# A change to a kernel

A Trainium2 kernel in raw Bass. Each change is traced through the code before it is run; then its result is given, and at the end why.

## The inputs

From the reference program:

~~~python
D_MODEL = 1024
BATCH = 1
SEQ = 256
DEPTH = 2
CTX_LEN = 256
GRID_W = 64
N_EVEN = (DEPTH + 1) // 2
N_ODD = DEPTH // 2
EPS = 1e-6
NEG_INF = -1e30
ATT_HEADS = 8
ATT_KV_HEADS = 2
ATT_GROUP = ATT_HEADS // ATT_KV_HEADS
ATT_HEAD_DIM = 64
WINDOW = 128
ATT_BLOCK = 128
ROPE_BASE = 10000.0
DN_HEADS = 8
DN_HEAD_DIM = 64
DN_WIDTH = DN_HEADS * DN_HEAD_DIM
DN_CONV = 5
DN_CHUNK = 64
HYB_SPLITS = (ATT_HEADS * ATT_HEAD_DIM, ATT_KV_HEADS * ATT_HEAD_DIM, ATT_KV_HEADS * ATT_HEAD_DIM,
              3 * DN_WIDTH, DN_WIDTH, 2 * DN_HEADS, 2 * DN_HEADS)
HYB_IN = sum(HYB_SPLITS)
HYB_MIX = ATT_HEADS * ATT_HEAD_DIM + DN_WIDTH
SSM_D_INNER = 2 * D_MODEL
SSM_HEAD_DIM = 64
SSM_HEADS = SSM_D_INNER // SSM_HEAD_DIM
SSM_GROUPS = 4
SSM_STATE = 128
SSM_CONV = 5
SSM_CHUNK = 128
SSM_CONV_DIM = SSM_D_INNER + 2 * SSM_GROUPS * SSM_STATE
SSM_SPLITS = (SSM_D_INNER, SSM_CONV_DIM, 2 * SSM_HEADS)
SSM_IN = sum(SSM_SPLITS)
FFN_DIM = 2816
FFN_CONV = 3
f32 = jnp.float32
~~~

The reference program's inputs, by name, type and shape:

~~~text
x: float32 [1, 256, 1024]
c: float32 [1, 1024]
ctx: float32 [1, 256, 1024]
c_ctx: float32 [1024]
mod_w: float32 [2, 1024, 6144]
mod_b: float32 [2, 6144]
norm_mix_g: float32 [2, 1024]
norm_ffn_g: float32 [2, 1024]
ffn_up: float32 [2, 1024, 5632]
ffn_conv: float32 [2, 3, 5632]
ffn_down: float32 [2, 2816, 1024]
hyb_w_in: float32 [1, 1024, 2848]
hyb_w_out: float32 [1, 1024, 1024]
att_sink: float32 [1, 8]
dn_conv: float32 [1, 5, 1536]
dn_a_log: float32 [1, 2, 8]
dn_dt_bias: float32 [1, 2, 8]
dn_norm_g: float32 [1, 64]
ssm_w_in: float32 [1, 1024, 5184]
ssm_conv: float32 [1, 5, 3072]
ssm_a_log: float32 [1, 2, 32]
ssm_dt_bias: float32 [1, 2, 32]
ssm_d: float32 [1, 32]
ssm_norm_g: float32 [1, 2048]
ssm_w_out: float32 [1, 2048, 1024]
final_g: float32 [1024]
~~~

## The kernel

This version passes the check below. Parts that the changes do not touch are left out, as marked.

~~~python
from contextlib import ExitStack
import numpy as np
import concourse.bass as bass
from concourse import mybir
ALU = mybir.AluOpType
ACT = mybir.ActivationFunctionType
AXX = mybir.AxisListType.X
F32 = mybir.dt.float32
F32R = mybir.dt.float32r
P = 128
D = 1024
KD = D // P
LC = 256
LL = 256
T = LC + LL
# ... lines 16 to 18 left out
AH, AKV, HD = 8, 2, 64
# ... lines 20 to 22 left out
DNC = 64
# ... lines 24 to 53 left out
def constants():
# ... lines 55 to 64 left out
    tok = np.arange(LL)
# ... lines 66 to 80 left out
    row = np.zeros((P, 8 * P))
# ... lines 82 to 84 left out
        for par in range(2):
# ... lines 86 to 102 left out
        self.sem, self.base = sem, 0
    def at(self, n):
        return self.base + n
    def end(self, n):
        self.base += n
class Chain:
    def __init__(self, sem):
        self.sem, self.n = sem, 0
    def link(self, eng, ins):
        self.n += 1
        ins.then_inc(self.sem, 1)
        eng.wait_ge(self.sem, self.n)
class Stream:
# ... lines 116 to 119 left out
    def add(self, kind, parts):
# ... lines 121 to 128 left out
def hyb_loads(k, w):
# ... lines 130 to 132 left out
    for a in range(2):
        parts = []
        for j in range(2):
            for par in range(2):
                c0 = (4 * par + 2 * a + j) * HD
# ... lines 138 to 140 left out
    for c0 in range(AH * HD, C_BA, 2 * P):
# ... lines 142 to 144 left out
def col_loads(k, w, c0, c1, width=2 * P):
# ... lines 146 to 166 left out
        for par in range(2):
# ... lines 168 to 180 left out
def issue_loads(k, sp, upto):
    s = k.stream
    upto = min(upto, len(s.plan))
    while s.issued < upto:
        g = s.issued
        kind, n, parts = s.plan[g]
        if g >= 2:
            was, m, _ = s.plan[g - 2]
            if was == "split":
                sp.wait_ge(k.hi_done.sem, m + 1)
                sp.wait_ge(k.lo_done.sem, m + 1)
            else:
                sp.wait_ge(k.mod_used.sem, m + 1)
        for part in parts:
# ... lines 195 to 202 left out
            sp.dma_start(dst, src).then_inc(s.landed[g % 2], 16)
# ... lines 204 to 213 left out
def split_lo(k, dve, g, width=None):
# ... lines 215 to 218 left out
    lo = view(k, k.wlo[:, n % 2, :], width)
    dve.tensor_tensor(lo, raw, hi.bitcast(F32), ALU.subtract).then_inc(k.lo_done.sem, 1)
# ... lines 221 to 224 left out
def stage_setup(k, a):
    nc = k.nc
    with ExitStack() as st:
        xtok = st.enter_context(nc.sbuf_tensor("xtok", [P, T // P, D], F32))
        rows = st.enter_context(nc.sbuf_tensor("rows", [P, len(ROWS), P], F32))
        src = {
            "norm_mix_g": a["norm_mix_g"], "norm_ffn_g": a["norm_ffn_g"], "final_g": a["final_g"],
# ... lines 232 to 238 stand in the diff
            return x.rearrange("(r n) -> r n", n=P)
        ffn_rows = flat(a["ffn_conv"])
        block = st.enter_context(nc.Block())
        @block.sync
        def _(sp):
            for t in range(T // P):
                s = a["ctx"] if t < 2 else a["x"]
                sp.dma_start(xtok[:, t, :], s[0, (t % 2) * P:(t % 2) * P + P, :]).then_inc(k.s_in, 16)
            issue_loads(k, sp, 2)
        @block.gpsimd
        def _(pool):
            pool.memset(k.condpad[:, :, :], 0.0).then_inc(k.s_set, 1)
            pool.memset(k.ones[:, :], 1.0).then_inc(k.s_set, 1)
            pool.memset(k.eps[:, :], EPS).then_inc(k.s_set, 1)
            pool.memset(k.one1[:, :], 1.0).then_inc(k.s_set, 1)
        @block.scalar
        def _(act):
            act.dma_start(k.base[:, :], a["k_base"]).then_inc(k.s_rows, 16)
            n = 1
            for t, parts in enumerate(ROWS):
                at = 0
                for name, cnt in parts:
# ... lines 261 to 263 left out
                    elif name == "dn_norm_g":
                        for h in range(2):
                            act.dma_start(rows[at:at + 1, t, h * HD:h * HD + HD], a["dn_norm_g"]).then_inc(k.s_rows, 16)
# ... lines 267 to 288 left out
        def _(pe):
# ... lines 290 to 301 left out
            pe.matmul(k.pb[6][:, 0:AH + SH], k.ones[0:1, :], k.sinkrow[0:1, :], start=True, stop=True).then_inc(k.s_turn.sem, 1)
# ... lines 303 to 320 left out
def mod_products(k, pe, m):
    g, half = divmod(m, 2)
    load = k.mod_load[m]
    await_load(k, pe, load)
    if half == 0 and g > 0:
        pe.wait_ge(k.mod_out, g)
    w = k.stream.raw[:, load % 2, :].rearrange("p (k n) -> p k n", k=4)
    for j in range(4):
        mm = pe.matmul(k.pb[7][32 * j:32 * j + 32, :], k.condpad[:, 4 * half + j, :], w[:, j, :],
                       start=(half == 0), stop=(half == 1))
    mm.then_inc(k.mod_used.sem, 1)
def mod_row(k, act, g):
    act.wait_ge(k.mod_used.sem, 2 * g + 2)
    act.activation(k.modrow[:, :], k.pb[7][:, :], ACT.Copy).then_inc(k.mod_rowed, 1)
def mod_turn(k, pe, g):
    pe.wait_ge(k.mod_rowed, g + 1)
    for j in range(4):
        mm = pe.matmul(k.pb[7][:, 2 * j:2 * j + 2], k.modrow[:, j * P:j * P + P], k.pick, start=True, stop=True)
    mm.then_inc(k.mod_turned, 1)
def mod_bias(k, dve, g):
    layer, i = divmod(g, 12)
    dve.wait_ge(k.mod_turned, g + 1)
    at = COL[f"mod_b{layer}"] + 4 * i
    b = k.par[:, at:at + 4].rearrange("p (m s) -> p m s", s=1).to_broadcast([P, 4, 2])
    mod = k.mod[:, layer, 4 * i:4 * i + 4, :]
    dve.tensor_tensor(mod, k.pb[7][:, 0:8].rearrange("p (m s) -> p m s", s=2), b, ALU.add).then_inc(k.mod_out, 1)
    part = i // 2
    if part in (1, 4):
        which = part // 3
        dve.wait_ge(k.mod_out, g + 1)
# ... lines 351 to 379 stand in the diff
    with ExitStack() as st:
        sq = st.enter_context(nc.sbuf_tensor(f"sq_{layer}{which}", [P, 2, n], F32))
        acc = st.enter_context(nc.sbuf_tensor(f"ssq_{layer}{which}", [P, n], F32))
        rstd = st.enter_context(nc.sbuf_tensor(f"rstd_{layer}{which}", [P, n], F32))
        xn = st.enter_context(nc.sbuf_tensor(f"xn_{layer}{which}", [P, 2, n], F32))
        h = sq
# ... lines 386 to 399 stand in the diff
                    act.wait_ge(lo_done.sem, lo_done.at(c - 1))
                for i, s in enumerate(segs):
                    w = slice(s * LC - t0, s * LC - t0 + LC)
                    sh = k.mod[:, layer, (3 * which) * KD + c, s:s + 1]
                    ins = act.activation(h[:, c % 2, w], xn[:, c % 2, w], ACT.Identity, bias=sh,
                                         scale=k.gain[:, layer, which, c, s:s + 1])
                ins.then_inc(h_done.sem, 1)
                act.wait_ge(h_done.sem, h_done.at(c + 1))
# ... lines 408 to 415 stand in the diff
                dve.wait_ge(sq_done.sem, sq_done.at(c + 1))
                if c == 0:
                    dve.tensor_copy(acc[:, :], sq[:, 0, :]).then_inc(acc_done.sem, 1)
# ... lines 419 to 426 stand in the diff
                        dve.wait_ge(h_done.sem, h_done.at(c - 1))
                    dve.tensor_tensor(xn[:, c % 2, :], k.xT[:, c, t0:T], rstd[:, :], ALU.mult).then_inc(xn_done.sem, 1)
                if c >= 1:
                    dve.wait_ge(hi_done.sem, hi_done.at(c))
                    dve.tensor_tensor(lT[:, c - 1, :], h[:, (c - 1) % 2, :], hT[:, c - 1, :].bitcast(F32),
# ... lines 432 to 437 left out
        mm = pe.matmul(out, wh, xh, start=(start and n == 0), stop=False)
# ... lines 439 to 441 left out
        mm = pe.matmul(out, wl, xh, start=False, stop=(stop and n == last))
    return mm
def conv_taps(k, dve, acc, bank, w, taps, n_seg):
# ... lines 445 to 447 left out
    order = [j for j in range(taps) if j != half]
    for n, j in enumerate(order):
# ... lines 450 to 452 left out
        ins = dve.scalar_tensor_tensor(out=ao, in0=bo, scalar=w(j), in1=ao, op0=ALU.mult, op1=ALU.add)
# ... lines 454 to 456 left out
def stage_hyb_in(k, g0, hT, lT, qkvT, zT, ba, attq):
    nc = k.nc
    n_slots = 12
    with ExitStack() as st:
        acc = st.enter_context(nc.sbuf_tensor("conv_acc", [P, 4, T], F32))
# ... lines 462 to 478 left out
        block = st.enter_context(nc.Block())
# ... lines 480 to 482 left out
        def _(sp):
            issue_loads(k, sp, g0 + n_slots + 2)
# ... lines 485 to 502 left out
        def _(act):
            split_hi(k, act, g0)
            def silu(i):
                act.wait_ge(out_done.sem, out_done.at(i + 1))
                act.activation(qkvT[:, chunks[i][4], :], acc[:, conv_n[i] % 4, :], ACT.Silu).then_inc(silu_done.sem, 1)
            for i, (s, m, w, kind, c) in enumerate(chunks):
                if m == 0 and s + 1 < n_slots:
                    split_hi(k, act, g0 + s + 1, 48 if s + 1 == n_slots - 1 else None)
                if kind == "conv":
# ... lines 512 to 514 left out
                    act.activation(acc[:, conv_n[i] % 4, :], k.pb[i % 4][:, :], ACT.Copy, scale=taps(c)(2)).then_inc(seed_done.sem, 1)
# ... lines 516 to 518 left out
        def _(dve):
            split_lo(k, dve, g0)
            for i, (s, m, w, kind, c) in enumerate(chunks):
                if m == 0 and s + 1 < n_slots:
                    split_lo(k, dve, g0 + s + 1, 48 if s + 1 == n_slots - 1 else None)
                if kind == "conv":
                    dve.wait_ge(seed_done.sem, seed_done.at(conv_n[i] + 1))
                    ins = conv_taps(k, dve, acc[:, conv_n[i] % 4, :], k.pb[i % 4][:, :], taps(c), 5, 2)
                else:
                    dve.wait_ge(mm_done.sem, mm_done.at(i + 1))
                    ins = dve.tensor_copy(c, k.pb[i % 4][0:w, :])
# ... lines 530 to 536 stand in the diff
    kt = 2 * n_slots
    with ExitStack() as st:
        mm_done, out_done = k.tallies["row"]
        block = st.enter_context(nc.Block())
        @block.sync
        def _(sp):
            issue_loads(k, sp, g0 + n_slots + 2)
# ... lines 544 to 566 left out
        def _(act):
            for s in range(n_slots):
                split_hi(k, act, g0 + s)
        @block.vector
        def _(dve):
            for s in range(n_slots):
                split_lo(k, dve, g0 + s)
            for m in range(KD):
                dve.wait_ge(mm_done.sem, mm_done.at(m + 1))
                for s in segs:
                    w = slice(s * LC, s * LC + LC)
                    pw = slice(s * LC - t0, s * LC - t0 + LC)
                    ins = dve.scalar_tensor_tensor(out=k.xT[:, m, w], in0=k.pb[m][:, pw],
                                                   scalar=k.mod[:, layer, gate * KD + m, s:s + 1],
                                                   in1=k.xT[:, m, w], op0=ALU.mult, op1=ALU.add)
                ins.then_inc(out_done.sem, 1)
    mm_done.end(KD)
    out_done.end(KD)
def stage_ffn_up(k, layer, g0, t0, hT, lT, gh, gl):
# ... lines 586 to 588 left out
    with ExitStack() as st:
        acc = st.enter_context(nc.sbuf_tensor(f"ffn_acc{layer}", [P, 4, n], F32))
        mm_done, seed_done, conv_done, silu_done, prod_done, gh_done, gl_done = k.tallies["up"]
        block = st.enter_context(nc.Block())
# ... lines 593 to 597 left out
        def _(sp):
            issue_loads(k, sp, g0 + KF + 2)
# ... lines 600 to 617 left out
        def _(act):
            split_hi(k, act, g0)
            def gate(s):
# ... lines 621 to 623 left out
            def hi(s):
                act.wait_ge(prod_done.sem, prod_done.at(s + 1))
                act.activation(gh[:, s, :], acc[:, (2 * s) % 4, :], ACT.Copy).then_inc(gh_done.sem, 1)
            for s in range(KF):
# ... lines 628 to 634 left out
                for m in range(2):
                    i = 2 * s + m
                    act.wait_ge(mm_done.sem, mm_done.at(i + 1))
                    act.activation(acc[:, i % 4, :], k.pb[i % 4][:, 0:n], ACT.Copy, scale=taps(i)(1)).then_inc(seed_done.sem, 1)
# ... lines 639 to 642 left out
        def _(dve):
            split_lo(k, dve, g0)
            def prod(s):
                a, b = acc[:, (2 * s) % 4, :], acc[:, (2 * s + 1) % 4, :]
                dve.wait_ge(silu_done.sem, silu_done.at(s + 1))
                dve.tensor_tensor(a, a, b, ALU.mult).then_inc(prod_done.sem, 1)
            def lo(s):
                dve.wait_ge(gh_done.sem, gh_done.at(s + 1))
                dve.tensor_tensor(gl[:, s, :], acc[:, (2 * s) % 4, :], gh[:, s, :].bitcast(F32), ALU.subtract).then_inc(gl_done.sem, 1)
            for s in range(KF):
                if s + 1 < KF:
# ... lines 654 to 660 stand in the diff
                    i = 2 * s + m
                    dve.wait_ge(seed_done.sem, seed_done.at(i + 1))
                    conv_taps(k, dve, acc[:, i % 4, :], k.pb[i % 4][:, 0:n], taps(i), 3, n_seg).then_inc(conv_done.sem, 1)
            prod(KF - 1)
            lo(KF - 2)
            lo(KF - 1)
    for t, cnt in zip(k.tallies["up"], (2 * KF, 2 * KF, 2 * KF, KF, KF, KF, KF)):
        t.end(cnt)
def stage_attention(k, a, attq, cath, catl, mod0, upto):
    nc = k.nc
    with ExitStack() as st:
# ... lines 672 to 678 left out
        cols = st.enter_context(nc.sbuf_tensor("softmax_cols", [P, 3, 8], F32))
# ... lines 680 to 685 left out
        block = st.enter_context(nc.Block())
        @block.sync
        def _(sp):
            sp.dma_start(kc[:, :], a["k_att"]).then_inc(s_k.sem, 16)
            issue_loads(k, sp, upto)
# ... lines 691 to 742 left out
        def _(act):
            n = len(units)
            def soft(u):
# ... lines 746 to 748 left out
                act.activation(sc[:, u % 3, 0:keys[u]], sc[:, u % 3, 0:keys[u]], ACT.Exp, bias=cols[:, u % 3, 1:2],
                               accum_out=cols[:, u % 3, 2:3]).then_inc(exp_done.sem, 1)
                act.activation(cols[:, u % 3, 3:4], k.bcast[:, head:head + 1], ACT.Exp,
                               bias=cols[:, u % 3, 1:2]).then_inc(es_done.sem, 1)
# ... lines 753 to 771 left out
        def _(dve):
# ... lines 773 to 780 left out
            def scale(u):
# ... lines 782 to 788 left out
                ins = dve.scalar_tensor_tensor(out=s, in0=score_bank(u)[:, 0:keys[u]], scalar=HD ** -0.5,
# ... lines 790 to 827 left out
        k.vchain.link(dve, dve.scalar_tensor_tensor(out=p, in0=p, scalar=1.0 / c, in1=e, op0=ALU.add, op1=ALU.mult))
    k.vchain.link(dve, dve.scalar_tensor_tensor(out=p, in0=p, scalar=1.0, in1=s, op0=ALU.add, op1=ALU.mult))
# ... lines 830 to 832 left out
def delta_constants(k, st):
    nc = k.nc
    d = Deltas()
    def sb(name, shape, dt=F32):
        return st.enter_context(nc.sbuf_tensor(name, shape, dt))
    d.kc = sb("dn_consts", [P, 14 * DNC + DNC + 8 * P + 16 + 8 * 16 + T])
    at = 0
# ... lines 840 to 846 left out
    d.row = take(8 * P).rearrange("p (r n) -> p r n", r=8)
# ... lines 848 to 851 left out
def delta_buffers(k, d, st):
    nc = k.nc
    def sb(name, shape, dt=F32):
        return st.enter_context(nc.sbuf_tensor(name, shape, dt))
# ... lines 856 to 859 left out
    d.cols = sb("dn_cols", [P, 5, NCH, 8])
    d.scols = sb("dn_step_cols", [P, 4, NCH, 8])
def stage_delta_prep(k, a, d, qkvT, ba):
# ... lines 863 to 865 left out
    with ExitStack() as st:
        sq = st.enter_context(nc.sbuf_tensor("dn_sq", [P, 2, T], F32))
        g = st.enter_context(nc.sbuf_tensor("dn_gate", [48, 4, T], F32))
        rows16 = st.enter_context(nc.sbuf_tensor("dn_rows", [16, 4, T], F32))
        block = st.enter_context(nc.Block())
        @block.sync
        def _(sp):
            sp.dma_start(d.kc[:, :], a["k_dn"]).then_inc(s_k.sem, 16)
        @block.scalar
        def _(act):
            for c in range(8):
                if c >= 2:
                    act.wait_ge(ss_done.sem, ss_done.at(c - 1))
                act.activation(sq[:, c % 2, :], qkvT[:, c, :], ACT.Square).then_inc(sq_done.sem, 1)
            act.activation(g[32:48, 0, :], ba[32:48, :], ACT.Abs, bias=k.dncol[32:48, 1:2]).then_inc(tmp_done.sem, 1)
            act.wait_ge(ss_done.sem, ss_done.at(8))
            act.activation(rows16[0:16, 0, :], k.pb[0][0:16, :], ACT.Sqrt, bias=k.eps[0:16, 0:1]).then_inc(rt_done.sem, 1)
            act.activation(rows16[0:16, 1, :], ba[0:16, :], ACT.Sigmoid).then_inc(tmp_done.sem, 1)
            act.wait_ge(tmp_done.sem, tmp_done.at(1))
            act.activation(g[32:48, 1, :], g[32:48, 0, :], ACT.Exp, scale=-1.0).then_inc(tmp_done.sem, 1)
# ... lines 886 to 889 left out
            for r in range(8):
                act.wait_ge(gb_done.sem, gb_done.at(r + 1))
                act.activation(d.grow[:, r, :], k.pb[r % 2][:, :], ACT.Copy).then_inc(gr_done.sem, 1)
            act.wait_ge(dd_done.sem, dd_done.at(1))
            act.activation(d.cols[:, 2:5, :, :], d.cols[:, 2:5, :, :], ACT.Exp).then_inc(ex_done.sem, 1)
        @block.tensor
        def _(pe):
# ... lines 897 to 899 left out
                pe.matmul(k.pb[0][0:16, :], d.rowsum[:, c, :], sq[:, c % 2, :], start=(c == 0), stop=(c == 7)).then_inc(ss_done.sem, 1)
            pe.wait_ge(rc_done.sem, rc_done.at(1))
            for c in range(8):
# ... lines 903 to 913 stand in the diff
                            o = (v * 4 + c) * DNC
                            mm = pe.matmul(k.pb[4 + n % 2][r, o:o + HD], qkvT[r, 4 + 4 * v + c, n * DNC:n * DNC + DNC],
                                           k.ident[r, r], start=True, stop=True)
# ... lines 917 to 926 stand in the diff
                    for par in range(2):
                        r = slice(par * HD, par * HD + HD)
                        o = n * 8 + dr * 4
# ... lines 930 to 937 stand in the diff
            k.vchain.link(dve, dve.tensor_tensor(g[32:48, 3, :], g[32:48, 3, :], g[32:48, 2, :], ALU.add))
            k.vchain.link(dve, dve.tensor_scalar(g[0:16, 0, :], g[32:48, 3, :], k.dncol[32:48, 3:4], None, ALU.mult))
# ... lines 940 to 952 stand in the diff
            dve.tensor_copy(d.cols[:, 2, :, :], d.cols[:, 0, :, :])
            for dr in range(2):
                end = d.grow[:, 4 * dr:4 * dr + 4, :].rearrange("p r (n i) -> p n r i", i=DNC)[:, :, :, (DNC - 1) * (1 - dr)]
                dve.tensor_copy(d.cols[:, 4, :, 4 * dr:4 * dr + 4], end)
                ins = dve.tensor_tensor(d.cols[:, 3, :, 4 * dr:4 * dr + 4], end, d.cols[:, 0, :, 4 * dr:4 * dr + 4], ALU.subtract)
            ins.then_inc(dd_done.sem, 1)
            dve.wait_ge(ex_done.sem, ex_done.at(1))
# ... lines 960 to 968 stand in the diff
def stage_delta_inverse(k, d, qkvT, mod0, upto):
    nc = k.nc
    (gr_done, df_done, de_done, mq_done, tt_done, t2_done, t2c_done, o_done, x_done, xc_done, y_done, up_done, qx_done,
     qe_done) = k.tallies["di"]
    with ExitStack() as st:
        def sb(name, shape):
            return st.enter_context(nc.sbuf_tensor(name, shape, F32))
# ... lines 976 to 980 left out
        block = st.enter_context(nc.Block())
        G = k.pb[6]
# ... lines 983 to 992 left out
        def each():
            for r in range(8):
                for par in range(2):
                    yield r, slice(par * HD, par * HD + HD)
# ... lines 997 to 999 left out
        def _(sp):
            issue_loads(k, sp, upto)
        @block.tensor
        def _(pe):
            def gram(n):
# ... lines 1005 to 1016 stand in the diff
                for r, q in each():
                    mm = pe.matmul(G[q, r * DNC:r * DNC + DNC], d.TT[q, n, r, :], k.ident[q, q], start=True, stop=True)
                mm.then_inc(t2_done.sem, 1)
# ... lines 1020 to 1059 left out
        def _(act):
# ... lines 1061 to 1063 left out
            def turned(n):
                act.wait_ge(t2_done.sem, t2_done.at(n + 1))
                act.activation(Tm[:, n % 4, :, :], v8(G[:, :]), ACT.Copy).then_inc(t2c_done.sem, 1)
# ... lines 1067 to 1089 left out
        def _(pool):
            for n in range(NCH):
                gt = v24(d.grow[:, :, n * DNC:n * DNC + DNC])
                pool.wait_ge(qx_done.sem, qx_done.at(n + 1))
                for dr in range(2):
                    ins = pool.tensor_tensor(gt[:, dr, :, :], gt[:, dr, :, :], qkvT[:, 0:4, n * DNC:n * DNC + DNC], ALU.mult)
                ins.then_inc(qe_done.sem, 1)
        @block.vector
        def _(dve):
            def differences(n):
                gcol = bc(d.cols[:, 0, n, :].rearrange("p (r o) -> p r o", o=1), [P, 8, DNC])
                k.vchain.link(dve, dve.tensor_tensor(dec[:, :, :], d.grow[:, :, n * DNC:n * DNC + DNC], gcol, ALU.subtract))
                neg = bc(d.neg[:, :, :].rearrange("p d (o i) -> p d o i", o=1), [P, 2, 4, DNC])
                dve.tensor_tensor(v24(dec[:, :, :]), v24(dec[:, :, :]), neg, ALU.min).then_inc(df_done.sem, 1)
            def matrices(n):
                at = AT[:, n % 4, :, :]
                dve.wait_ge(de_done.sem, de_done.at(n + 1))
# ... lines 1107 to 1114 stand in the diff
                beta = bc(d.cols[:, 1, n, :].rearrange("p (r o) -> p r o", o=1), [P, 8, DNC])
                k.vchain.link(dve, dve.tensor_tensor(at, at, beta, ALU.mult))
                k.vchain.link(dve, dve.tensor_tensor(v24(d.TT[:, n, :, :]), v24(at), mask(0), ALU.mult))
                eye = bc(d.eye.rearrange("p (o i) -> p o i", o=1), [P, 8, DNC])
# ... lines 1119 to 1152 left out
def stage_delta_scan(k, d, qkvT, o):
    nc = k.nc
    ks_done, rho_done, w_done, u_done, ds_done, s_done, o_done, oc_done = k.tallies["ds"]
    with ExitStack() as st:
        def sb(name, shape):
            return st.enter_context(nc.sbuf_tensor(name, shape, F32))
# ... lines 1159 to 1163 left out
        block = st.enter_context(nc.Block())
# ... lines 1165 to 1199 left out
        def _(act):
            for s in range(NCH):
                act.wait_ge(o_done.sem, o_done.at(s + 1))
                for dr in range(2):
                    n = chunk(dr, s)
                    ins = act.activation(o[:, dr, :, n * DNC:n * DNC + DNC],
                                         v8(k.pb[3 + s % 2][:, :])[:, 4 * dr:4 * dr + 4, :], ACT.Copy)
                ins.then_inc(oc_done.sem, 1)
        @block.vector
        def _(dve):
            for s in range(NCH):
# ... lines 1211 to 1214 left out
                for dr in range(2):
                    v = d.kvtok[:, chunk(dr, s), 1, :, :]
                    rr = rho[:, 4 * dr:4 * dr + 4, :]
                    ins = dve.tensor_tensor(rr, v, rr, ALU.subtract) if s > 0 else dve.tensor_copy(rr, v)
# ... lines 1219 to 1237 left out
def stage_delta_out(k, d_row, d_rowsum, o, zT, cath, catl):
    nc = k.nc
    add_done, sq_done, ss_done, rt_done, rc_done, b_done, z_done, y_done, h_done, l_done = k.tallies["do"]
# ... lines 1241 to 1244 left out
        block = st.enter_context(nc.Block())
        @block.scalar
        def _(act):
            for c in range(4):
                act.wait_ge(add_done.sem, add_done.at(c + 1))
                if c >= 2:
                    act.wait_ge(ss_done.sem, ss_done.at(c - 1))
                act.activation(sq[:, c % 2, :], o[:, 0, c, :], ACT.Square).then_inc(sq_done.sem, 1)
            act.wait_ge(ss_done.sem, ss_done.at(4))
            act.activation(rs[0:16, :], k.pb[0][0:16, :], ACT.Sqrt, bias=k.eps[0:16, 0:1], scale=1.0 / HD).then_inc(rt_done.sem, 1)
            act.activation(zT[:, :, :], zT[:, :, :], ACT.Silu).then_inc(z_done.sem, 1)
            for c in range(4):
                act.wait_ge(y_done.sem, y_done.at(c + 1))
                act.activation(cath[:, c, :], y[:, c, :], ACT.Copy).then_inc(h_done.sem, 1)
        @block.tensor
        def _(pe):
            for c in range(4):
                pe.wait_ge(sq_done.sem, sq_done.at(c + 1))
                pe.matmul(k.pb[0][0:16, :], d_rowsum[:, c, :], sq[:, c % 2, :], start=(c == 0), stop=(c == 3)).then_inc(ss_done.sem, 1)
            pe.wait_ge(rc_done.sem, rc_done.at(1))
            for c in range(4):
                pe.matmul(k.pb[1 + c][:, :], d_row[0:16, c, :], rs[0:16, :], start=True, stop=True).then_inc(b_done.sem, 1)
# ... lines 1267 to 1284 left out
def stage_ssm_in(k, g0, hT, lT, xtok, BT, btok, CT, dtf, zs):
# ... lines 1286 to 1289 left out
    n_slots = 21
    n_tok = 20
    with ExitStack() as st:
        acc = st.enter_context(nc.sbuf_tensor("ssm_acc", [P, 4, T], F32))
        xf = st.enter_context(nc.sbuf_tensor("ssm_x", [P, 4, T], F32))
        block = st.enter_context(nc.Block())
# ... lines 1296 to 1300 left out
        def _(sp):
            issue_loads(k, sp, g0 + n_slots + 2)
# ... lines 1303 to 1336 left out
        def _(act):
# ... lines 1338 to 1344 left out
            def tok(i):
# ... lines 1346 to 1388 left out
        block = st.enter_context(nc.Block())
        @block.sync
        def _(sp):
            sp.dma_start(kc[:, :], a["k_ssm"]).then_inc(s_k.sem, 16)
        @block.scalar
        def _(act):
            act.activation(dtf[:, 2, :], dtf[:, 0, :], ACT.Abs, bias=k.smcol[0:H2, 1:2]).then_inc(abs_done.sem, 1)
            act.wait_ge(abs_done.sem, abs_done.at(1))
            act.activation(dtf[:, 2, :], dtf[:, 2, :], ACT.Exp, scale=-1.0).then_inc(exp_done.sem, 1)
            act.wait_ge(d_done.sem, d_done.at(1))
            act.activation(gc[:, 2:5, :, :], gc[:, 2:5, :, :], ACT.Exp).then_inc(e_done.sem, 1)
        @block.tensor
        def _(pe):
            pe.wait_ge(g_done.sem, g_done.at(2))
            for t in range(4):
                pe.transpose(k.pb[0][:, t * H2:t * H2 + H2], dtf[:, 1, t * P:t * P + P], k.ident[0:H2, 0:H2])
                mm = pe.transpose(k.pb[1][:, t * H2:t * H2 + H2], dtf[:, 0, t * P:t * P + P], k.ident[0:H2, 0:H2])
            mm.then_inc(tr_done.sem, 1)
            pe.wait_ge(gc_done.sem, gc_done.at(1))
            for dr in range(2):
                mm = pe.matmul(k.pb[2][:, dr * P:dr * P + P], lastfirst[:, dr, :], gc[:, 0, :, dr * SH:dr * SH + SH], start=True, stop=True)
            mm.then_inc(ge_done.sem, 1)
# ... lines 1411 to 1437 left out
def stage_ssd_states(k, xtok, btok, BT, CT, gc, tri, S, scm):
# ... lines 1439 to 1441 left out
    with ExitStack() as st:
        xw = st.enter_context(nc.sbuf_tensor("x_weighted", [P, 2, SI], F32))
        tmp = st.enter_context(nc.sbuf_tensor("state_decayed", [P, 2, 512], F32))
        block = st.enter_context(nc.Block())
# ... lines 1446 to 1461 left out
        def _(dve):
            for t in range(2):
                dve.wait_ge(sc_done.sem, sc_done.at(t + 1))
                for dr in range(2):
                    m = bc(tri[:, dr, :].rearrange("p (o n) -> p o n", o=1), [P, SG, P])
                    ins = dve.tensor_tensor(scm[:, t, dr, :, :], k.pb[t][:, :].rearrange("p (g n) -> p g n", g=SG), m, ALU.mult)
# ... lines 1468 to 1475 left out
            for i, (dr, t, rd, wr) in enumerate(items):
                if i + 1 < len(items):
                    weigh(i + 1)
                for g in range(SG):
# ... lines 1480 to 1484 left out
                    else:
# ... lines 1486 to 1488 left out
                        ins = dve.tensor_tensor(S[:, dr, wr, w], tmp[:, g % 2, :], bank, ALU.add)
# ... lines 1490 to 1492 left out
def stage_ssd_out(k, xtok, CT, gc, dtf, S, scm, zs, y, ssq):
    nc = k.nc
    (xd_done, xt_done, gr_done, df_done, de_done, m_done, in_done, it_done, inu_done, y_done, sq_done, skip_done) = k.tallies["so"]
    units = [(t, g, hb) for t in range(2) for g in range(SG) for hb in range(2)]
    NU = len(units)
    with ExitStack() as st:
        def sb(name, shape):
            return st.enter_context(nc.sbuf_tensor(name, shape, F32))
# ... lines 1501 to 1504 left out
        block = st.enter_context(nc.Block())
# ... lines 1506 to 1568 left out
        def _(pool):
            for t in range(2):
                pool.tensor_tensor(y[:, t, :].rearrange("p (h n) -> p h n", h=SH), xtok[:, 2 + t, :].rearrange("p (h n) -> p h n", h=SH),
                                   heads(k.bcast[:, AH:AH + SH], SH), ALU.mult).then_inc(skip_done.sem, 1)
        @block.vector
        def _(dve):
# ... lines 1575 to 1597 left out
            def combine_inter(q):
# ... lines 1599 to 1602 left out
                for dr in range(2):
                    dve.wait_ge(in_done.sem, in_done.at(2 * q + dr + 1))
                    eg = heads(gc[:, 3, 2 + t, dr * SH + 8 * g:dr * SH + 8 * g + 8], 8)
                    ins = dve.tensor_tensor(h8(inter[:, dr, :]), h8(k.pb[6 + dr][:, :]), eg, ALU.mult)
# ... lines 1607 to 1630 left out
def stage_ssd_finish(k, y, ssq, yh, yl):
    nc = k.nc
    rt_done, rc_done, n_done, tr_done, g_done, h_done, l_done = k.tallies["sf"]
    with ExitStack() as st:
        ng = st.enter_context(nc.sbuf_tensor("y_gained", [P, 4, LL], F32))
        block = st.enter_context(nc.Block())
        @block.scalar
        def _(act):
            act.activation(ssq[:, :], ssq[:, :], ACT.Sqrt, bias=k.eps[:, 0:1], scale=1.0 / 512).then_inc(rt_done.sem, 1)
            for c in range(16):
                act.wait_ge(tr_done.sem, tr_done.at(c + 1))
                if c >= 4:
                    act.wait_ge(l_done.sem, l_done.at(c - 3))
                col = k.par[:, COL["ssm_norm_g"] + c:COL["ssm_norm_g"] + c + 1]
                act.activation(ng[:, c % 4, :], k.pb[c % 4][:, 0:LL], ACT.Copy, scale=col).then_inc(g_done.sem, 1)
                act.wait_ge(g_done.sem, g_done.at(c + 1))
                act.activation(yh[:, c, :], ng[:, c % 4, :], ACT.Copy).then_inc(h_done.sem, 1)
        @block.tensor
        def _(pe):
            for c in range(16):
                if c % 4 == 0:
                    pe.wait_ge(n_done.sem, n_done.at(2 * (c // 4) + 2))
                if c >= 4:
                    pe.wait_ge(g_done.sem, g_done.at(c - 3))
                for t in range(2):
                    mm = pe.transpose(k.pb[c % 4][:, t * P:t * P + P], y[:, t, c * P:c * P + P], k.ident)
                mm.then_inc(tr_done.sem, 1)
        @block.vector
        def _(dve):
            dve.wait_ge(rt_done.sem, rt_done.at(1))
            dve.reciprocal(ssq[:, :], ssq[:, :]).then_inc(rc_done.sem, 1)
            dve.wait_ge(rc_done.sem, rc_done.at(1))
            for g in range(SG):
                for t in range(2):
                    yy = y[:, t, g * 512:g * 512 + 512]
                    dve.tensor_scalar(yy, yy, ssq[:, 4 * t + g:4 * t + g + 1], None, ALU.mult).then_inc(n_done.sem, 1)
            for c in range(16):
                dve.wait_ge(h_done.sem, h_done.at(c + 1))
                dve.tensor_tensor(yl[:, c, :], ng[:, c % 4, :], yh[:, c, :].bitcast(F32), ALU.subtract).then_inc(l_done.sem, 1)
    for t, cnt in zip(k.tallies["sf"], (1, 1, 8, 16, 16, 16, 16)):
        t.end(cnt)
def stage_final(k, out):
    nc = k.nc
    tr_done, ev_done, sq_done, rt_done, rc_done, y_done, s_out, g_done = k.tallies["fin"]
    with ExitStack() as st:
# ... lines 1676 to 1679 left out
        block = st.enter_context(nc.Block())
        @block.scalar
        def _(act):
            for c in range(KD):
                if c >= 2:
                    act.wait_ge(ev_done.sem, ev_done.at(c - 1))
                act.activation(sqv[:, c % 2, :], k.xT[:, c, LC:T], ACT.Square).then_inc(sq_done.sem, 1)
                g = k.par[:, COL["final_g"] + c:COL["final_g"] + c + 1]
                act.activation(xs[:, c, :], k.xT[:, c, LC:T], ACT.Copy, scale=g).then_inc(g_done.sem, 1)
            act.wait_ge(ev_done.sem, ev_done.at(KD))
            for t in range(2):
                ins = act.activation(ss[:, t:t + 1], k.pb[7 - t][:, 0:1], ACT.Sqrt, bias=k.eps[:, 0:1], scale=1.0 / D)
            ins.then_inc(rt_done.sem, 1)
        @block.tensor
        def _(pe):
            for c in range(KD):
                pe.wait_ge(sq_done.sem, sq_done.at(c + 1))
                for t in range(2):
                    mm = pe.matmul(k.pb[7 - t][:, 0:1], sqv[:, c % 2, t * P:t * P + P], k.ones[:, 0:1],
                                   start=(c == 0), stop=(c == KD - 1))
                mm.then_inc(ev_done.sem, 1)
            for c in range(KD):
                pe.wait_ge(g_done.sem, g_done.at(c + 1))
                for t in range(2):
                    mm = pe.transpose(k.pb[2 * t + c // 4][:, (c % 4) * P:(c % 4) * P + P], xs[:, c, t * P:t * P + P], k.ident)
            mm.then_inc(tr_done.sem, 1)
        @block.vector
        def _(dve):
            dve.wait_ge(rt_done.sem, rt_done.at(1))
            dve.reciprocal(ss[:, :], ss[:, :]).then_inc(rc_done.sem, 1)
            dve.wait_ge(rc_done.sem, rc_done.at(1))
            dve.wait_ge(tr_done.sem, tr_done.at(1))
            for t in range(2):
                for h in range(2):
                    dve.tensor_scalar(xg[:, t, h * 512:h * 512 + 512], k.pb[2 * t + h][:, :], ss[:, t:t + 1], None, ALU.mult).then_inc(y_done.sem, 1)
        @block.sync
        def _(sp):
            for t in range(2):
                sp.wait_ge(y_done.sem, y_done.at(2 * t + 2))
                sp.dma_start(out[0, t * P:t * P + P, :], xg[:, t, :]).then_inc(s_out.sem, 16)
            sp.wait_ge(s_out.sem, s_out.at(32))
# ... lines 1721 to 1735 left out
def build_program(nc, a, out, until=None, dump=None):
    k = Core()
    k.nc = nc
    with ExitStack() as ctx:
        def sb(name, shape, dt=F32, stack=ctx):
            return stack.enter_context(nc.sbuf_tensor(name, shape, dt))
        def sem(name):
            return ctx.enter_context(nc.semaphore(name))
# ... lines 1744 to 1747 left out
        k.par = sb("params", [P, len(ROWS) * P])
        k.mod = sb("mod", [P, 2, 48, 2])
        k.gain = sb("mod_gain", [P, 2, 2, KD, 2])
# ... lines 1751 to 1753 left out
        k.ones = sb("ones", [P, P])
        k.one1 = sb("one_column", [P, 1])
        k.eps = sb("eps", [P, 1])
# ... lines 1757 to 1761 left out
        k.pb = [ctx.enter_context(nc.psum_tensor(f"bank{i}", [P, 512], F32)) for i in range(8)]
# ... lines 1763 to 1766 left out
        k.vchain = Chain(sem("vector_chain"))
        k.tallies = {n: tuple(Tally(sem(f"{n}_{x}")) for x in names.split()) for n, names in TALLIES.items()}
        k.n_rows = 1 + sum(2 if n == "dn_norm_g" else 1 for r in ROWS for n, _ in r) + 6
        k.mod_rowed, k.mod_turned, k.mod_out = (sem(n) for n in ("mod_rowed", "mod_turned", "mod_out"))
        k.mod_load = []
        mod_loads(k, a["mod_w"][0], 0, 4)
        g_hyb = hyb_loads(k, a["hyb_w_in"][0])
# ... lines 1774 to 1792 left out
                return False
            dump(k, bufs)
            return True
# ... lines 1796 to 1802 stand in the diff
            ba = sb("dn_ba", [48, T], stack=l0)
            cath, catl = acts(l0, "cat_att", 4, T)
            with ExitStack() as st:
# ... lines 1806 to 1812 stand in the diff
                    stage_hyb_in(k, g_hyb, hT, lT, qkvT, zT, ba, attq)
                    if stop("hyb", qkvT=qkvT, zT=zT, attq=attq, ba=ba):
                        return
# ... lines 1816 to 1818 left out
            with ExitStack() as st:
# ... lines 1820 to 1842 left out
        with ExitStack() as l1:
            zs = sb("ssm_z", [P, 2, SI], stack=l1)
            ssq = sb("ssm_ssq", [P, 2 * SG], stack=l1)
            with ExitStack() as st:
# ... lines 1847 to 1852 left out
                with ExitStack() as gs:
                    hT, lT = acts(gs, "h1", KD, T)
# ... lines 1855 to 1882 left out
def ffn(k, layer, t0, g_up, g_down, acts, ring):
    n = T - t0
    with ExitStack() as st:
        gh, gl = acts(st, f"ffn{layer}_g", KF, n)
        ring(st, f"ffn{layer}")
        with ExitStack() as gs:
            hT, lT = acts(gs, f"ffn{layer}_h", KD, n)
# ... lines 1890 to 1909 left out
~~~

## The check

Each version is built for the chip and then run in the instruction-level simulator with its race detector on. The run must end, and the outputs must be finite and agree with the reference within bounds. A version can fail by a data race, a semaphore race, a deadlock, NaN or inf, wrong values, a read of memory that it has not written, or a refusal by the build. The simulator fills memory that was never written with NaN and refuses most reads of bytes that still belong to an earlier tile.

## Change 1, to the kernel above

~~~diff
--- before.py
+++ after.py
@@ -232,7 +232,6 @@
             "mod_b0": a["mod_b"][0], "mod_b1": a["mod_b"][1], "c_ctx": a["c_ctx"], "c": a["c"],
             "ssm_norm_g": a["ssm_norm_g"], "dn_conv": a["dn_conv"], "ssm_conv": a["ssm_conv"],
         }
-        n_small = 0
         def flat(x):
             while len(x.shape) > 1:
                 x = x.rearrange("a b ... -> (a b) ...") if len(x.shape) > 2 else x.rearrange("a b -> (a b)")
@@ -351,29 +350,9 @@
         c0 = 4 * (i % 2)
         at = COL["norm_ffn_g" if which else "norm_mix_g"] + layer * KD + c0
         gb = k.par[:, at:at + 4].rearrange("p (m s) -> p m s", s=1).to_broadcast([P, 4, 2])
-        dve.scalar_tensor_tensor(out=k.gain[:, layer, which, c0:c0 + 4, :], in0=mod, scalar=1.0, in1=gb,
-                                 op0=ALU.add, op1=ALU.mult)
-def stage_modulation(k, g0, g1, upto):
-    with ExitStack() as st:
-        block = st.enter_context(k.nc.Block())
-        @block.sync
-        def _(sp):
-            issue_loads(k, sp, upto)
-        @block.tensor
-        def _(pe):
-            for g in range(g0, g1):
-                mod_products(k, pe, 2 * g)
-                mod_products(k, pe, 2 * g + 1)
-                mod_turn(k, pe, g)
-        @block.scalar
-        def _(act):
-            for g in range(g0, g1):
-                mod_row(k, act, g)
-        @block.vector
-        def _(dve):
-            for g in range(g0, g1):
-                mod_bias(k, dve, g)
-def stage_norm(k, layer, which, t0, hT, lT):
+        k.vchain.link(dve, dve.scalar_tensor_tensor(out=k.gain[:, layer, which, c0:c0 + 4, :], in0=mod, scalar=1.0,
+                                                    in1=gb, op0=ALU.add, op1=ALU.mult))
+def stage_norm(k, layer, which, t0, hT, lT, mods=(), upto=0):
     nc = k.nc
     n = T - t0
     segs = [s for s in range(2) if s * LC >= t0]
@@ -386,14 +365,21 @@
         ts = k.tallies["norm"]
         sq_done, acc_done, sum_done, root_done, xn_done, h_done, hi_done, lo_done = ts
         block = st.enter_context(nc.Block())
+        @block.sync
+        def _(sp):
+            issue_loads(k, sp, upto)
         @block.scalar
         def _(act):
             for c in range(KD):
                 if c >= 2:
                     act.wait_ge(acc_done.sem, acc_done.at(c - 1))
                 act.activation(sq[:, c % 2, :], k.xT[:, c, t0:T], ACT.Square).then_inc(sq_done.sem, 1)
+            for g in mods[:1]:
+                mod_row(k, act, g)
             act.wait_ge(sum_done.sem, sum_done.at(1))
-            act.activation(rstd[:, :], k.pb[7][:, 0:n], ACT.Sqrt, bias=k.eps[:, 0:1], scale=1.0 / D).then_inc(root_done.sem, 1)
+            act.activation(rstd[:, :], k.pb[6][:, 0:n], ACT.Sqrt, bias=k.eps[:, 0:1], scale=1.0 / D).then_inc(root_done.sem, 1)
+            for g in mods[1:]:
+                mod_row(k, act, g)
             for c in range(KD):
                 act.wait_ge(xn_done.sem, xn_done.at(c + 1))
                 if c >= 2:
@@ -408,8 +394,16 @@
                 act.activation(hT[:, c, :], h[:, c % 2, :], ACT.Copy).then_inc(hi_done.sem, 1)
         @block.tensor
         def _(pe):
+            def modulate(g):
+                mod_products(k, pe, 2 * g)
+                mod_products(k, pe, 2 * g + 1)
+                mod_turn(k, pe, g)
+            for g in mods[:1]:
+                modulate(g)
             pe.wait_ge(acc_done.sem, acc_done.at(KD))
-            pe.matmul(k.pb[7][:, 0:n], k.ones[:, :], acc[:, :], start=True, stop=True).then_inc(sum_done.sem, 1)
+            pe.matmul(k.pb[6][:, 0:n], k.ones[:, :], acc[:, :], start=True, stop=True).then_inc(sum_done.sem, 1)
+            for g in mods[1:]:
+                modulate(g)
         @block.vector
         def _(dve):
             for c in range(KD):
@@ -419,8 +413,12 @@
                 else:
                     dve.wait_ge(acc_done.sem, acc_done.at(c))
                     dve.tensor_tensor(acc[:, :], acc[:, :], sq[:, c % 2, :], ALU.add).then_inc(acc_done.sem, 1)
+            for g in mods[:1]:
+                mod_bias(k, dve, g)
             dve.wait_ge(root_done.sem, root_done.at(1))
             k.vchain.link(dve, dve.reciprocal(rstd[:, :], rstd[:, :]))
+            for g in mods[1:]:
+                mod_bias(k, dve, g)
             for c in range(KD + 1):
                 if c < KD:
                     if c >= 2:
@@ -530,7 +528,7 @@
                 ins.then_inc(out_done.sem, 1)
     for t, cnt in zip(k.tallies["gemm"], (len(chunks), 12, len(chunks), 12)):
         t.end(cnt)
-def stage_row_gemm(k, layer, gate, g0, n_slots, pairs_of, t0, order=None):
+def stage_row_gemm(k, layer, gate, g0, n_slots, pairs_of, t0):
     nc = k.nc
     n = T - t0
     segs = [s for s in range(2) if s * LC >= t0]
@@ -654,7 +652,6 @@
                     split_lo(k, dve, g0 + s + 1)
                 if s >= 1:
                     prod(s - 1)
-                    lo(s - 1) if False else None
                 if s >= 2:
                     lo(s - 2)
                 for m in range(2):
@@ -903,11 +900,12 @@
                 if c >= 2:
                     pe.wait_ge(nq_done.sem, nq_done.at(c - 1))
                 pe.matmul(k.pb[2 + c % 2][:, :], d.row[0:16, c, :], rows16[0:16, 0, :], start=True, stop=True).then_inc(bq_done.sem, 1)
-            pe.wait_ge(nq_done.sem, nq_done.at(8))
             for n in range(NCH):
                 if n >= 2:
                     pe.wait_ge(tc_done.sem, tc_done.at(n - 1))
-                for v in range(2):
+                for v in (1, 0):
+                    if n == 0 and v == 0:
+                        pe.wait_ge(nq_done.sem, nq_done.at(8))
                     for c in range(4):
                         for par in range(2):
                             r = slice(par * HD, par * HD + HD)
@@ -917,10 +915,6 @@
                 mm.then_inc(tk_done.sem, 1)
             pe.wait_ge(scan_done.sem, scan_done.at(2))
             pe.wait_ge(tmp_done.sem, tmp_done.at(2))
-            for r in range(8):
-                if r >= 2:
-                    pe.wait_ge(gr_done.sem, gr_done.at(r - 1))
-                pe.matmul(k.pb[r % 2][:, :], d.row[0:16, r, :], rows16[0:16, 2 + r // 4, :], start=True, stop=True).then_inc(gb_done.sem, 1)
             for n in range(NCH):
                 tok = slice(n * DNC, n * DNC + DNC)
                 for dr in range(2):
@@ -930,8 +924,19 @@
                         pe.matmul(k.pb[6][r, o:o + 4], rows16[0:16, 2 + dr, tok], d.colsel[0:16, dr * 2 + par, :], start=True, stop=True)
                         mm = pe.matmul(k.pb[6][r, 64 + o:64 + o + 4], rows16[0:16, 1, tok], d.colsel[0:16, dr * 2 + par, :], start=True, stop=True)
             mm.then_inc(col_done.sem, 1)
+            for r in range(8):
+                if r >= 2:
+                    pe.wait_ge(gr_done.sem, gr_done.at(r - 1))
+                pe.matmul(k.pb[r % 2][:, :], d.row[0:16, r, :], rows16[0:16, 2 + r // 4, :], start=True, stop=True).then_inc(gb_done.sem, 1)
         @block.vector
         def _(dve):
+            dve.wait_ge(rt_done.sem, rt_done.at(1))
+            dve.reciprocal(rows16[0:16, 0, :], rows16[0:16, 0, :]).then_inc(rc_done.sem, 1)
+            for c in range(8):
+                dve.wait_ge(bq_done.sem, bq_done.at(c + 1))
+                q = qkvT[:, c, :]
+                dve.scalar_tensor_tensor(out=q, in0=q, scalar=HD ** -0.5 if c < 4 else 1.0, in1=k.pb[2 + c % 2][:, :],
+                                         op0=ALU.mult, op1=ALU.mult).then_inc(nq_done.sem, 1)
             k.vchain.link(dve, dve.tensor_scalar(g[32:48, 3, :], ba[32:48, :], k.dncol[32:48, 1:2], 0.0, ALU.add, ALU.max))
             dve.wait_ge(tmp_done.sem, tmp_done.at(3))
             log1p_of(k, dve, g[32:48, 1, :], g[32:48, 0, :], g[32:48, 2, :])
@@ -940,13 +945,6 @@
             dve.wait_ge(s_k.sem, s_k.at(16))
             dve.tensor_tensor_scan(rows16[0:16, 2, :], d.step[0:16, :], g[0:16, 0, :], 0.0, ALU.mult, ALU.add).then_inc(scan_done.sem, 1)
             dve.tensor_tensor_scan(rows16[0:16, 3, ::-1], d.step[0:16, :], g[0:16, 0, ::-1], 0.0, ALU.mult, ALU.add).then_inc(scan_done.sem, 1)
-            dve.wait_ge(rt_done.sem, rt_done.at(1))
-            dve.reciprocal(rows16[0:16, 0, :], rows16[0:16, 0, :]).then_inc(rc_done.sem, 1)
-            for c in range(8):
-                dve.wait_ge(bq_done.sem, bq_done.at(c + 1))
-                q = qkvT[:, c, :]
-                dve.scalar_tensor_tensor(out=q, in0=q, scalar=HD ** -0.5 if c < 4 else 1.0, in1=k.pb[2 + c % 2][:, :],
-                                         op0=ALU.mult, op1=ALU.mult).then_inc(nq_done.sem, 1)
             dve.wait_ge(col_done.sem, col_done.at(1))
             k.vchain.link(dve, dve.tensor_copy(d.cols[:, 0:2, :, :], k.pb[6][:, 0:128].rearrange("p (a n r) -> p a n r", a=2, n=NCH)))
             dve.wait_ge(gr_done.sem, gr_done.at(8))
@@ -960,9 +958,8 @@
             k.vchain.link(dve, dve.tensor_tensor(d.cols[:, 3, :, :], d.cols[:, 3, :, :], d.cols[:, 1, :, :], ALU.mult))
             for o in range(4):
                 dve.tensor_copy(d.scols[:, o, :, 0:4], d.cols[:, o + 1, :, 0:4])
-                for h in range(2):
-                    for s in range(4):
-                        ins = dve.tensor_copy(d.scols[:, o, 4 * h + s, 4:8], d.cols[:, o + 1, 4 * h + 3 - s, 4:8])
+                ins = dve.tensor_copy(d.scols[:, o, :, 4:8].rearrange("p (h s) r -> p h s r", h=2),
+                                      d.cols[:, o + 1, :, 4:8].rearrange("p (h s) r -> p h s r", h=2)[:, :, ::-1, :])
             k.vchain.link(dve, ins)
     for t, cnt in zip(k.tallies["dp"], (16, 8, 8, 1, 1, 8, 8, 3, 2, 8, 8, 1, 8, 8, 1, 1)):
         t.end(cnt)
@@ -1005,12 +1002,12 @@
                 if n >= 1:
                     pe.wait_ge(t2c_done.sem, t2c_done.at(n))
                 tok = slice(n * DNC, n * DNC + DNC)
-                for v in range(2):
-                    for c in range(4):
+                for c in range(4):
+                    for v in range(2):
                         for par in range(2):
                             r = slice(par * HD, par * HD + HD)
-                            o = (v * 4 + c) * DNC
-                            mm = pe.matmul(G[r, o:o + DNC], qkvT[r, 4 + c, tok], qkvT[r, 4 * (1 - v) + c, tok], start=True, stop=True)
+                            o = c * P + v * DNC
+                            mm = pe.matmul(G[r, o:o + DNC], qkvT[r, 4 + c, tok], qkvT[r, c + 4 * v, tok], start=True, stop=True)
                 mm.then_inc(gr_done.sem, 1)
             def turn(n):
                 pe.wait_ge(tt_done.sem, tt_done.at(n + 1))
@@ -1107,8 +1104,7 @@
                 dve.wait_ge(gr_done.sem, gr_done.at(n + 1))
                 for dr in range(2):
                     sl = slice(4 * dr, 4 * dr + 4)
-                    gk = G[:, 0:256].rearrange("p (c i) -> p c i", c=4)
-                    gq = G[:, 256:512].rearrange("p (c i) -> p c i", c=4)
+                    gq, gk = (G[:, :].rearrange("p (c v i) -> p v c i", c=4, v=2)[:, v, :, :] for v in range(2))
                     dve.tensor_tensor(d.mq[:, n, sl, :], gq, dec[:, sl, :], ALU.mult)
                     ins = dve.tensor_tensor(at[:, sl, :], gk, dec[:, sl, :], ALU.mult)
                 k.vchain.link(dve, ins)
@@ -1796,7 +1792,6 @@
         stage_setup(k, a)
         if stop("setup", xT=k.xT):
             return
-        stage_modulation(k, 0, 4, g_hyb + 2)
         with ExitStack() as l0:
             qkvT = sb("dn_qkv", [P, 12, T], stack=l0)
             zT = sb("dn_z", [P, 4, T], stack=l0)
@@ -1806,7 +1801,7 @@
                 attq = sb("att_qkv", [P, 6, T], stack=st)
                 with ExitStack() as gs:
                     hT, lT = acts(gs, "h0", KD, T)
-                    stage_norm(k, 0, 0, 0, hT, lT)
+                    stage_norm(k, 0, 0, 0, hT, lT, range(4), g_hyb + 2)
                     if stop("norm", hT=hT, lT=lT):
                         return
                     ring(gs, "hyb")
~~~

### Trace

1. The hunks, in order.
 - Setup: `n_small = 0` goes.
 - `mod_bias`: the gain instruction now ends in `k.vchain.link`.
 - `stage_modulation` goes. `stage_norm` gains `mods` and `upto`, a sync block with `issue_loads`, `modulate` on PE, `mod_row` on ACT and `mod_bias` on DVE; its sum moves from `k.pb[7]` to `k.pb[6]`.
 - `stage_row_gemm` loses `order`; `stage_ffn_up` loses an `if False` expression.
 - `stage_delta_prep`, PE: transposes go `v` in (1, 0) with the `nq_done` wait moved; the column matmuls (bank 6) now precede the row broadcasts (banks 0 and 1).
 - `stage_delta_prep`, DVE: the reciprocal and normalisation move to the front; the 8 small `scols` copies per `o` become one reversed copy.
 - `stage_delta_inverse`: the Gram columns in bank 6 get a new layout, as do their readers.
 - `build_program`: the modulation call goes; the first norm gets `range(4), g_hyb + 2`.

2. Dead names. No printed line uses `n_small` or `order`, and the FFN line evaluated to None. The callers of `stage_row_gemm` and other possible callers of `stage_modulation` are left out, so those names rest there.

3. Does the merged norm deadlock? `mods` is `range(4)`, so `mods[:1]` is g=0 and `mods[1:]` is 1, 2, 3.
 - PE starts with products 0 and 1, bringing `mod_used` to 2, then `mod_turn(0)` waits `mod_rowed >= 1`.
 - ACT first does eight squares; from c=2 they wait for `acc_done`, which DVE raises from `sq_done` alone, without PE. ACT then reaches `mod_row(0)`, which waits `mod_used >= 2` and raises `mod_rowed` to 1.
 - PE turns, DVE does `mod_bias(0)`, and `mod_out` is 1.
 - PE waits `acc_done.at(KD)`, already raised, and sums into bank 6. ACT takes the root, DVE the reciprocal.
 - For g=1, PE waits `mod_out >= 1` (true), ACT does `mod_row(1)` on `mod_used >= 4`, and DVE follows. For g=3 the waits are `mod_out >= 3`, `mod_used >= 8`, `mod_rowed >= 4`, each fed by an engine standing at that point of its list.
 No cycle appears.

4. Do the loads keep up? Four groups of two loads make loads 0 to 7, so with `g_hyb` = 8 (its index follows `mod_loads(..., 0, 4)`) `upto` is 10. Setup issues 0 and 1. Load 2 waits for `mod_used` of load 0, and load 9 for that of load 7. PE raises all eight inside this same block. Calls with the defaults give `upto = 0`, and the while loop makes no trip.

5. Is bank 7 shared badly? The norm sum would have met the modulation products there, but it is now in bank 6, and the root reads `k.pb[6][:, 0:n]`. Within bank 7, `mod_turn` overwrites after `mod_rowed` shows ACT's read complete, and the next group's products wait `mod_out`, which shows DVE's read complete. Between half 0 and half 1 of one group PE issues nothing else into that bank, so no `first_mm` clears an open sum.

6. Is `modrow` overwritten while PE still reads it? ACT's `mod_row(g+1)` waits for `mod_used` of the later products, issued on PE after `mod_turn(g)`. The Trainium skill states that matmuls start and complete in program order, which orders the read before the write.

7. Does ACT use `k.mod` and `k.gain` before they are written? Groups 0 and 1 give part 0, the shift columns 0 to 7; groups 2 and 3 give part 1, the gain. ACT reads both after `xn_done.at(c + 1)`. Before any `xn`, DVE has issued `mod_bias(1)` to `mod_bias(3)`. `mod_bias(3)` has `dve.wait_ge(k.mod_out, g + 1)`, that is 4, which needs all four mod writes. The two gain writes are each followed by the chain's own wait, which the new link supplies. So an `xn` increment implies all of them without relying on queue order.

8. Does the link break chain counts? `Chain.link` counts at build time, and all its printed uses are on DVE, emitted in program order. The gain's number precedes that of whatever DVE issues next, so the count stays consistent, in stages that run `mod_bias` beside other work too.

9. Delta prep, front of DVE. `rt_done` comes after ACT waited for `ss_done.at(8)`, so all squares of `qkvT` have been read before the normalisation writes it. PE waits `rc_done`, broadcasts into banks 2 and 3 and, from c=2, waits `nq_done.at(c - 1)`; DVE raises that directly. DVE then waits `tmp_done.at(3)`, which ACT raises after the exp with no need of DVE's scans. ACT's lines 886 to 889 are left out; the copies feeding `tc_done` presumably sit there, unchanged. PE reaches the transposes without the scans, so no loop forms.

10. Transposes with v=1 first: they read chunks 8 to 11. The normalisation touches chunks 0 to 7 only. For n=0, v=0 the wait `nq_done.at(8)` now stands before chunks 4 to 7 are read; later n follow it on the same queue. Column `o = (v * 4 + c) * DNC` is unchanged, and the final `mm` is the last issued, so `tk_done` covers both halves.

11. Columns before rows. Column matmuls read `rows16` rows 1, 2 and 3, guarded by `scan_done.at(2)` and `tmp_done.at(2)`, both still before them. No other printed line of the stage uses bank 6. DVE reads it after `col_done`, while PE writes banks 0 and 1. Bank 0's earlier contents were read by the Sqrt, whose `rt_done` leads through `rc_done` to PE. DVE then waits `gr_done.at(8)`, fed by PE and ACT alone.

12. Are the reversed copies equal? Old: `4 * h + s` takes `4 * h + 3 - s`. New: split 8 chunks as h=2, s=4, reverse s: h=1, s=0 takes chunk 7, s=3 takes chunk 4, the same. The operand has three free dims of 2, 4, 4 with a negative middle step; a negative step is already used in the scan's `::-1`. The sources follow a chained write, and the last copy is linked.

13. Gram layout. Old: v=0 took `qkvT` 4 + c (k) in columns 0 to 255, v=1 took q. New: `c + 4 * v` gives q for v=0 and k for v=1, at `c * 128 + v * 64`. The largest is 3*128 + 64 + 63 = 511, inside the bank. The reader splits `(c v i)` the same way and unpacks `gq, gk` as v=0, 1. `mq` still takes gq, `at` gk, each with one PSUM input on DVE.

14. Space: the norm stage now runs with modulation, but no tensor is added; the stream and `modrow` are kept on `k`.

15. Weighing. No fault was found in the printed lines. The riskiest access is ACT's read of `k.gain` and `k.mod` in the merged norm, closed by the new `k.vchain.link` and the `mod_out` wait ahead of `xn_done`. The remaining doubt is in omitted callers. The forecast is a pass.

Verdict before the run: it passes the check (chance of passing: 90 in 100).

### Result

The version passed the check.

## Why change 1 passed

A near version deadlocked:

~~~text
DeadlockException: Deadlock detected!
simulate(): machine quiescent with 17 timeline(s) still parked — deadlock:
  core 0 I-249: parked on SemWait { wait: SyncWait { sync_type: semaphore, id: 245, ant_name: Some("mod_out"), wait_mode: sem_ge_imm, wait_value: Some(5), wait_reg: None }, receive_overhead_ns: 4 }
  core 0 I-405: parked on SemWait { wait: SyncWait { sync_type: semaphore, id: 120, ant_name: Some("norm_hi"), wait_mode: sem_ge_imm, wait_value: Some(1), wait_reg: None }, receive_overhead_ns: 7 }
[cut]
~~~

From that version to this one:

~~~diff
--- before.py
+++ after.py
@@ -351,6 +351,6 @@
         at = COL["norm_ffn_g" if which else "norm_mix_g"] + layer * KD + c0
         gb = k.par[:, at:at + 4].rearrange("p (m s) -> p m s", s=1).to_broadcast([P, 4, 2])
-        dve.scalar_tensor_tensor(out=k.gain[:, layer, which, c0:c0 + 4, :], in0=mod, scalar=1.0, in1=gb,
-                                 op0=ALU.add, op1=ALU.mult)
+        k.vchain.link(dve, dve.scalar_tensor_tensor(out=k.gain[:, layer, which, c0:c0 + 4, :], in0=mod, scalar=1.0,
+                                                    in1=gb, op0=ALU.add, op1=ALU.mult))
 def stage_norm(k, layer, which, t0, hT, lT, mods=(), upto=0):
     nc = k.nc
@@ -381,6 +381,4 @@
             for g in mods[1:]:
                 mod_row(k, act, g)
-            if mods:
-                act.wait_ge(k.mod_out, mods[-1] + 2)
             for c in range(KD):
                 act.wait_ge(xn_done.sem, xn_done.at(c + 1))
@@ -1006,7 +1004,9 @@
                 tok = slice(n * DNC, n * DNC + DNC)
                 for c in range(4):
-                    for par in range(2):
-                        r = slice(par * HD, par * HD + HD)
-                        mm = pe.matmul(G[r, c * P:c * P + P], qkvT[r, 4 + c, tok], qkvT[r, c:c + 5:4, tok], start=True, stop=True)
+                    for v in range(2):
+                        for par in range(2):
+                            r = slice(par * HD, par * HD + HD)
+                            o = c * P + v * DNC
+                            mm = pe.matmul(G[r, o:o + DNC], qkvT[r, 4 + c, tok], qkvT[r, c + 4 * v, tok], start=True, stop=True)
                 mm.then_inc(gr_done.sem, 1)
             def turn(n):
~~~

The riskiest place is the merged norm: ACT reads `k.mod` and `k.gain` for `h` in the block where DVE writes them. In the near version ACT first ran `act.wait_ge(k.mod_out, mods[-1] + 2)`, which with `range(4)` is 5. The code gives `mod_out` one increment per `mod_bias`, so groups 0 to 3 bring it to 4, and the gain instruction carried no increment. The message shows I-249 parked on `mod_out` at value 5. I-405, parked on `norm_hi` at 1, is likely DVE at `dve.wait_ge(hi_done.sem, hi_done.at(c))` for c=1, starved by that ACT wait.

This version drops the wait and orders the data on DVE. `dve.wait_ge(k.mod_out, g + 1)` in `mod_bias(3)` needs all four writes to `k.mod`, and `k.vchain.link` makes DVE wait for each gain write before it issues any `xn`. ACT's `act.wait_ge(xn_done.sem, xn_done.at(c + 1))` then implies both. The deciding rule comes from the code: a wait may not ask for more than its increments can supply. Dropping the wait without the link is not run.

On a chip. No chip run of this version is shown, and a pass in the simulator leaves that open.

The trace in hindsight. The forecast was right. Step 7 decided it: four `mod_out` increments, a wait for 4, and the link close the read of `k.gain` and `k.mod`; step 3's walk shows no cycle.

Step 3 errs in "PE waits `acc_done.at(KD)`, already raised": PE is released there by ACT's row copy, which follows the eighth square but not DVE's eighth accumulation, so PE may arrive first. The same step's "`mod_out >= 1` (true)" is likewise not assured on arrival. Both waits are met without PE's later work, so no cycle results.

Step 4's `g_hyb` of 8 and step 9's "presumably" rest on left-out lines, as do the callers in step 2. The pass settles these doubts for the simulator. Step 2's "No printed line uses `n_small` or `order`" is too wide: `conv_taps` prints an `order`, but that is a local of its own and not the dropped parameter of `stage_row_gemm`.

To carry over. When two stages are merged and a cross-engine wait replaces a block boundary, count the increments the semaphore can receive by then, and check that an increment vouches for each write.
